# A change to a kernel

A Trainium2 kernel in raw Bass for eight cores. Each change is traced through the code before it is run; then its result is given, and at the end why.

## The inputs

From the reference program:

~~~python
D_MODEL = 1024
BATCH = 8
SEQ = 2048
DEPTH = 4
DEC_BATCH = 128
DEC_SEQ = 4
PAST_LEN = 16384
PAGE_SIZE = 128
N_MIXERS = 2
N_CONV = (DEPTH + 1) // 2
N_POOL = DEPTH // 2
CONV_W = 3
POOL_WINDOWS = (2, 4, 8, 16)
N_POOL_GROUPS = len(POOL_WINDOWS)
POOL_GROUP = D_MODEL // N_POOL_GROUPS
POOL_HIST = max(POOL_WINDOWS) - 1
D_FF = 2816
N_NORMS = 6
EPS = 1e-6
kernel_name = "macaron_conv_pool_hybrid_step"
def setup_inputs(seed: int = 0) -> dict:
    key = jax.random.key(seed)
    ks = jax.random.split(key, 14)
    f32 = jnp.float32
    nrm = lambda k, shape, sc: jax.random.normal(k, shape, f32) * sc
    return {
        "x_prompt": nrm(ks[0], (BATCH, SEQ, D_MODEL), 1.0),
        "x_sample": nrm(ks[1], (DEC_BATCH, DEC_SEQ, D_MODEL), 1.0),
        "state_conv": nrm(ks[2], (N_CONV, DEC_BATCH, CONV_W - 1, D_MODEL), 1.0),
        "state_pool": nrm(ks[3], (N_POOL, DEC_BATCH, POOL_HIST, D_MODEL), 1.0),
        "norm_gains": 1.0 + nrm(ks[4], (DEPTH, N_NORMS, D_MODEL), 0.1),
        "ffn_w_gate": nrm(ks[5], (DEPTH, 2, D_MODEL, D_FF), D_MODEL ** -0.5),
        "ffn_w_up": nrm(ks[6], (DEPTH, 2, D_MODEL, D_FF), D_MODEL ** -0.5),
        "ffn_w_down": nrm(ks[7], (DEPTH, 2, D_FF, D_MODEL), D_FF ** -0.5),
        "conv_w_in": nrm(ks[8], (N_CONV, D_MODEL, 3 * D_MODEL), D_MODEL ** -0.5),
        "conv_kernel": nrm(ks[9], (N_CONV, CONV_W, D_MODEL), CONV_W ** -0.5),
        "conv_w_out": nrm(ks[10], (N_CONV, D_MODEL, D_MODEL), D_MODEL ** -0.5),
        "pool_w_group": nrm(ks[11], (N_POOL, N_POOL_GROUPS, POOL_GROUP, POOL_GROUP), POOL_GROUP ** -0.5),
        "pool_scale": 1.0 + nrm(ks[12], (N_POOL, D_MODEL), 0.1),
    }
~~~

## The kernel

This version passes the check below. Parts that the changes do not touch are left out, as marked.

~~~python
import collections
import numpy as np
import concourse.bass as bass
import concourse.mybir as mybir
from concourse.bass_utils import run_bass_kernel_spmd
F32 = mybir.dt.float32
BF16 = mybir.dt.bfloat16
AF = mybir.ActivationFunctionType
ALU = mybir.AluOpType
D = 1024
DFF = 2816
NCH = 8
NFC = 22
SEQ = 2048
NSQ = 16
NSM = NSQ * 4
NTOK = SEQ + NSM
TS = 424
NT = 5
LAST = NT - 1
NPL = SEQ - LAST * TS
HIST = 15
SW = NSQ * 19
RING = 8
SLOTW = 3072
NXS = 2
NACC = 5
EPS = 1e-6
N_CORES = 8
N_LAYERS = 4
N_SLOTS = 4 * 44 + 2 * 11 + 2 * 1
TW = NCH * TS
TABLE_NS = 1283.0
def mm_ns(w):
    return 2.4 + w / 2.4
def dve_ns(n):
    return 160.0 + n / 0.96
def act_ns(n):
    return 172.0 + n / 1.2
def pool_ns(n):
    return 154.0 + 2.27 * n
class Prog:
    def __init__(self, nc):
        self.nc = nc
        self.eng = {}
        for name in ("pe", "act", "dve", "pool", "sp"):
            self.eng[name] = dict(sem=nc.alloc_semaphore("s_" + name), count=0, waited={}, ops=[])
        self.lastw = {}
        self.readers = {}
        self.dma_cnt = {}
        self.final_tokens = {}
        self.free = {n: 0.0 for n in self.eng}
        self.est_w = collections.defaultdict(float)
        self.est_r = collections.defaultdict(float)
        self.table = "silu"
    def dma_sem(self, name):
        s = self.nc.alloc_semaphore(name)
        self.dma_cnt[s.num] = 0
        return s
    def ready(self, reads, writes):
        t = 0.0
        for r in reads:
            t = max(t, self.est_w[r])
        for w in writes:
            t = max(t, self.est_w[w], self.est_r[w])
        return t
    def op(self, eng, fn, reads=(), writes=(), cost=500.0, dma_sem=None, final=False, table=None):
        e = self.eng[eng]
        deps = {}
        def add(tok):
            if tok is None:
                return
            k = tok[0].num
            if k not in deps or deps[k][1] < tok[1]:
                deps[k] = tok
        for r in reads:
            add(self.lastw.get(r))
        for w in writes:
            add(self.lastw.get(w))
            for tok in self.readers.get(w, {}).values():
                add(tok)
        waits = []
        for k, (sem, val) in deps.items():
            if eng == "pe" and sem is e["sem"]:
                continue
            if e["waited"].get(k, 0) >= val:
                continue
            e["waited"][k] = val
            waits.append((sem, val))
        if dma_sem is not None:
            self.dma_cnt[dma_sem.num] += 16
            tok = (dma_sem, self.dma_cnt[dma_sem.num])
            inc = (dma_sem, 16)
        else:
            e["count"] += 1
            tok = (e["sem"], e["count"])
            inc = (e["sem"], 1)
        e["ops"].append((waits, fn, inc))
        start = max(self.free[eng], self.ready(reads, writes))
        if table is not None and table != self.table:
            self.table = table
            start = max(self.free[eng] + TABLE_NS, start)
        if dma_sem is not None:
            self.free[eng] = start + 60.0
        else:
            self.free[eng] = start + cost
        end = start + cost + 60.0
        for r in reads:
            self.readers.setdefault(r, {})[tok[0].num] = tok
            self.est_r[r] = max(self.est_r[r], end)
        for w in writes:
            self.lastw[w] = tok
            self.readers[w] = {}
            self.est_w[w] = end
            self.est_r[w] = 0.0
        if final:
            self.final_tokens[tok[0].num] = tok
        return tok
    def emit(self):
        nc = self.nc
        finals = list(self.final_tokens.values())
        class FirstWait:
            def __init__(self, h):
                self._h = h
                self._pend = None
            def __getattr__(self, name):
                attr = getattr(self._h, name)
                if not callable(attr):
                    return attr
                def g(*a, **k):
                    ins = attr(*a, **k)
                    if self._pend is not None and hasattr(ins, "_wait_ge"):
                        s_, v_ = self._pend
                        self._pend = None
                        ins._wait_ge(s_, v_)
                    return ins
                return g
        def replay(name, h):
            px = FirstWait(h)
            for waits, fn, inc in self.eng[name]["ops"]:
                for s, v in waits[:-1]:
                    h.wait_ge(s, v)
                px._pend = waits[-1] if waits else None
                ins = fn(px)
                assert px._pend is None
                ins.then_inc(inc[0], inc[1])
        with nc.Block() as block:
            @block.tensor
            def _(h):
                replay("pe", h)
            @block.scalar
            def _(h):
                replay("act", h)
            @block.vector
            def _(h):
                replay("dve", h)
            @block.gpsimd
            def _(h):
                replay("pool", h)
            @block.sync
            def _(h):
                replay("sp", h)
                for s, v in finals:
                    h.wait_ge(s, v)
class Chain:
    def __init__(self):
        self.items = collections.deque()
    def op(self, eng, fn, reads=(), writes=(), **kw):
        self.items.append(("ops", [(eng, fn, list(reads), list(writes), kw)]))
    def group(self, ops):
        self.items.append(("ops", ops))
    def mark(self, m):
        self.items.append(("mark", m))
    def need(self, m):
        self.items.append(("need", m))
    def call(self, fn):
        self.items.append(("call", fn))
class Sched:
    SLACK = {"pe": 0.0, "act": 900.0, "dve": 1100.0, "pool": 1500.0, "sp": 4000.0}
    AHEAD = {"pe": -300.0, "act": 300.0, "dve": 300.0, "pool": 600.0, "sp": 6000.0}
    def __init__(self, P):
        self.P = P
        self.chains = []
        self.done = set()
        self.floor = 0.0
    def now(self):
        return max(self.P.free["pe"], self.floor)
    def step(self, ch, forced):
        P = self.P
        kind, what = ch.items[0]
        if kind == "mark":
            self.done.add(what)
        elif kind == "need":
            if what not in self.done:
                return False
        elif kind == "call":
            what()
        else:
            if not forced:
                eng, fn, reads, writes, kw = what[0]
                now = self.now()
                if P.ready(reads, writes) > now + self.AHEAD[eng]:
                    return False
                if eng != "pe" and P.free[eng] > now + self.SLACK[eng]:
                    return False
            for eng, fn, reads, writes, kw in what:
                P.op(eng, fn, reads, writes, **kw)
        ch.items.popleft()
        return True
    def pump(self):
        for ch in self.chains:
            while ch.items and self.step(ch, False):
                pass
        self.chains = [c for c in self.chains if c.items]
    def force(self):
        for ch in self.chains:
            if not ch.items:
                continue
            kind, what = ch.items[0]
            if kind == "need" and what not in self.done:
                continue
            self.floor = max(self.floor, self.start_of(ch))
            assert self.step(ch, True)
            self.pump()
            return
        assert False, [c.items[0] for c in self.chains if c.items]
    def require(self, marker):
        self.pump()
        while marker not in self.done:
            self.force()
    def flush(self):
        self.pump()
        while self.chains:
            self.force()
def build_program():
    nc = bass.Bass("TRN2", target_bir_lowering=False)
    P = Prog(nc)
    S = Sched(P)
    x_in = nc.dram_tensor("x_in", [NT, 128, TW], F32, kind="ExternalInput").ap()
    sconv = nc.dram_tensor("sconv", [2, 128, NCH * NSQ * 2], F32, kind="ExternalInput").ap()
    spool = nc.dram_tensor("spool", [2, 128, NCH * SW], F32, kind="ExternalInput").ap()
    sold = nc.dram_tensor("sold", [2, NSQ, HIST, D], F32, kind="ExternalInput").ap()
    wstream = nc.dram_tensor("wstream", [N_SLOTS, 128, SLOTW], F32, kind="ExternalInput").ap()
    params_d = nc.dram_tensor("params", [128, 256], F32, kind="ExternalInput").ap()
    y_o = nc.dram_tensor("y_o", [NT, 128, TW], F32, kind="ExternalOutput").ap()
    cs_p = nc.dram_tensor("cs_p", [2, 128, NCH * 2], F32, kind="ExternalOutput").ap()
    cs_s = nc.dram_tensor("cs_s", [2, 128, NCH * NSQ * 2], F32, kind="ExternalOutput").ap()
    ps_p = nc.dram_tensor("ps_p", [2, 128, NCH * HIST], F32, kind="ExternalOutput").ap()
    ps_n = nc.dram_tensor("ps_n", [2, 128, NCH * NSM], F32, kind="ExternalOutput").ap()
    ps_old = nc.dram_tensor("ps_old", [2, NSQ, HIST - 4, D], F32, kind="ExternalOutput").ap()
    xd = nc.dram_tensor("xd", [NT, 128, TW], F32, kind="Internal").ap()
    hT = nc.alloc_sbuf_tensor("hT", [128, NT, NCH, TS], BF16)
    acc = nc.alloc_sbuf_tensor("acc", [128, NACC, TW], F32)
    accb = acc.bitcast(BF16).reshape([128, NACC, 2, NCH, TS])
    acc4 = acc.reshape([128, NACC, NCH, TS])
    xs = nc.alloc_sbuf_tensor("xs", [128, NXS, NCH, TS], F32)
    ring = nc.alloc_sbuf_tensor("ring", [128, RING, SLOTW], BF16)
    gt = nc.alloc_sbuf_tensor("gt", [128, 2, 4, TS], BF16)
    sa = nc.alloc_sbuf_tensor("sa", [128, 2, TS], F32)
    rs = nc.alloc_sbuf_tensor("rs", [128, NXS, TS], F32)
    params = nc.alloc_sbuf_tensor("params_sb", [128, 256], F32)
    ones_bf = nc.alloc_sbuf_tensor("ones_bf", [128, 128], BF16)
    epst = nc.alloc_sbuf_tensor("epst", [128, 2], F32)
    ZW = 2 + NPL + NSQ * 6
    zfw = nc.alloc_sbuf_tensor("zf", [128, 2 * ZW], F32)
    zf = [zfw[:, i * ZW:(i + 1) * ZW] for i in range(2)]
    tb = nc.alloc_sbuf_tensor("tb", [128, 2, TS], F32)
    zc = nc.alloc_sbuf_tensor("zc", [128, NCH, 2], F32)
    chist = nc.alloc_sbuf_tensor("chist", [128, NCH, NSQ * 2], F32)
    poolh = nc.alloc_sbuf_tensor("poolh", [128, NCH, HIST], F32)
    pw = nc.alloc_sbuf_tensor("pw", [128, 2048], BF16)
    samp = nc.alloc_sbuf_tensor("samp", [128, NCH * NSM], F32)
    psamp = samp[:, :].rearrange("p (c k) -> p c k", c=NCH)
    csamp = samp[:, 0:NCH * NSQ * 2].rearrange("p (c k) -> p c k", c=NCH)
    invc = nc.alloc_sbuf_tensor("invc", [128, 4, 16], F32)
    tmpf = nc.alloc_sbuf_tensor("tmpf", [128, 2, 16], F32)
    psa = [nc.alloc_psum_tensor(f"psa{i}", [128, 512], F32) for i in range(4)]
    pso = [nc.alloc_psum_tensor(f"pso{i}", [128, 512], F32) for i in range(3)]
    pss = nc.alloc_psum_tensor("pss", [128, 512], F32)
    ring_sem = [P.dma_sem(f"ring{i}") for i in range(RING)]
    xl_sem = [P.dma_sem(f"xl{i}") for i in range(NXS)]
    xst_sem = [P.dma_sem(f"xst{i}") for i in range(NXS)]
    us_sem = [P.dma_sem(f"us{i}") for i in range(2)]
    misc_sem = P.dma_sem("misc")
    chist_sem = P.dma_sem("chist")
# ... lines 286 to 292 left out
    def next_psa():
        i = cnt["psa"] % 4
        cnt["psa"] += 1
        return i
    def next_pso():
        i = cnt["pso"] % 3
        cnt["pso"] += 1
        return i
    SUBS = []
# ... lines 302 to 305 left out
    HALVES = [tuple(range((NT + 1) // 2)), tuple(range((NT + 1) // 2, NT))]
    LATE = [tuple(range(NT // 2)), tuple(range(NT // 2, NT))]
# ... lines 308 to 312 left out
    for si, (kind, l, s_) in enumerate(SUBS):
# ... lines 314 to 322 left out
    def issue_slots(upto):
        while ws["issued"] < min(upto, len(order)):
            i = ws["issued"]
            s = i % RING
            P.op("pool", lambda g, s=s, i=i: g.dma_start(out=ring[:, s, :], in_=wstream[order[i]]),
                 writes=[("slot", s)], dma_sem=ring_sem[s], cost=9000.0)
            ws["issued"] += 1
    def release(idxs):
        ws["rel"].update(idxs)
        while ws["ptr"] in ws["rel"]:
            ws["rel"].discard(ws["ptr"])
            ws["ptr"] += 1
        issue_slots(ws["ptr"] + RING)
    acc_free = collections.deque(range(NACC))
    acc_n = {"freed": 0, "taken": 0}
    def acc_take():
        if not acc_free:
            S.require(("accfree", acc_n["freed"]))
        return acc_free.popleft()
    def acc_give(a):
        acc_free.append(a)
        S.done.add(("accfree", acc_n["freed"]))
        acc_n["freed"] += 1
    def akeys(a, lo=0, hi=TW):
        return [("acc", a, c) for c in range(lo // TS, (hi - 1) // TS + 1)]
    def hkeys(t, cs=range(NCH)):
        return [("h", c, t) for c in cs]
    def xkeys(s, cs=range(NCH)):
        return [("xs", s, c) for c in cs]
    def gcol(l, n, c):
        return (l * 6 + n) * 8 + c
    def v4(ap):
        return ap.rearrange("p (s k) -> p s k", k=4)
    def npr_of(t):
        return TS if t < LAST else NPL
    def wid(t):
        return TS if t < LAST else NPL + NSM
    P.op("sp", lambda h: h.dma_start(out=params[:], in_=params_d), writes=[("params",)], dma_sem=misc_sem, cost=3000.0)
    P.op("dve", lambda v: v.memset(ones_bf[:], 1.0), writes=[("ones",)], cost=100.0)
    P.op("dve", lambda v: v.memset(epst[:, 0:1], EPS), writes=[("eps",)], cost=100.0)
# ... lines 363 to 369 left out
    amap = {}
    def ch_square(ch, src_fn, skeys_fn, t):
        w = wid(t)
        for half in range(2):
            cs = range(half * 4, half * 4 + 4)
            ch.op("act", lambda a, half=half: a.activation(out=hT[:, t, half * 4:half * 4 + 4, 0:w], in_=src_fn(half), func=AF.Square),
                  reads=skeys_fn(cs), writes=hkeys(t, cs), cost=act_ns(4 * w))
    def ch_stats(ch, t, s, half):
        w = wid(t)
        def f(pe):
            for c in range(NCH):
                mm = pe.matmul(pss[:, 0:w], lhsT=ones_bf[:], rhs=hT[:, t, c, 0:w], start=(c == 0), stop=(c == NCH - 1))
            return mm
        sc = (4.0 if half else 1.0) / D
        ei = 1 if half else 0
        ch.group([
            ("pe", f, hkeys(t) + [("ones",)], [("pss",)], dict(cost=8 * mm_ns(w))),
            ("act", lambda a: a.activation(out=pss[:, 0:w], in_=pss[:, 0:w], func=AF.Ln, scale=sc, bias=epst[:, ei:ei + 1]),
             [("pss",), ("eps",)], [("pss",)], dict(cost=act_ns(w) + 65.0, table="lnexp")),
            ("act", lambda a: a.activation(out=rs[:, s, 0:w], in_=pss[:, 0:w], func=AF.Exp, scale=-0.5),
             [("pss",)], [("rs", s)], dict(cost=act_ns(w), table="lnexp")),
        ])
    def ch_post(ch, l, n, t, s, a_of, half, split):
        w = wid(t)
        ch_square(ch, lambda hf: acc4[:, a_of(), hf * 4:hf * 4 + 4, 0:w], lambda cs: [("accof", t, c) for c in cs], t)
        ch_stats(ch, t, s, half)
        for hf in range(2):
            for c in range(hf * 4, hf * 4 + 4):
                gc_ = gcol(l, n, c)
                ch.op("dve", lambda v, c=c, gc_=gc_: v.scalar_tensor_tensor(
                    out=acc4[:, a_of(), c, 0:w], in0=acc4[:, a_of(), c, 0:w], scalar=params[:, gc_:gc_ + 1], in1=rs[:, s, 0:w],
                    op0=ALU.mult, op1=ALU.mult),
                    reads=[("accof", t, c), ("rs", s), ("params",)], writes=[("accof", t, c)], cost=dve_ns(w) + 40.0)
            cs = range(hf * 4, hf * 4 + 4)
            eng = "dve" if (split and hf == 1) else "pool"
            ch.op(eng, lambda g_, hf=hf: g_.tensor_tensor(
                out=xs[:, s, hf * 4:hf * 4 + 4, 0:w], in0=xs[:, s, hf * 4:hf * 4 + 4, 0:w], in1=acc4[:, a_of(), hf * 4:hf * 4 + 4, 0:w], op=ALU.add),
                reads=xkeys(s, cs) + [("accof", t, c) for c in cs], writes=xkeys(s, cs), cost=dve_ns(4 * w) if eng == "dve" else pool_ns(4 * w))
    def ch_pre(ch, l, n, t, s):
        w = wid(t)
        ch_square(ch, lambda hf: xs[:, s, hf * 4:hf * 4 + 4, 0:w], lambda cs: xkeys(s, cs), t)
        ch_stats(ch, t, s, False)
        for c in range(NCH):
            gc_ = gcol(l, n, c)
            ch.op("dve", lambda v, c=c, gc_=gc_: v.scalar_tensor_tensor(
                out=hT[:, t, c, 0:w], in0=xs[:, s, c, 0:w], scalar=params[:, gc_:gc_ + 1], in1=rs[:, s, 0:w],
                op0=ALU.mult, op1=ALU.mult),
                reads=[("xs", s, c), ("rs", s), ("params",)], writes=[("h", c, t)], cost=dve_ns(w) + 40.0)
    def ch_pool(ch, l, si, t, s, a_of):
        j = l // 2
        npr = npr_of(t)
        W = HIST + npr
        UW = 2 * W
        smp = t == LAST
        U = [0, UW] if not smp else [0, 0]
        A0 = 2 * UW if not smp else UW
        AW = 2 * max(W, SW)
        H = [A0 + AW, A0 + AW + 2 * SW]
        acf = lambda lo, n: acc[:, a_of(), lo:lo + n]
        pair = lambda lo, w_: acf(lo, 2 * w_).rearrange("p (i k) -> p i k", k=w_)
        zfl = lambda n, w_: zfw[:, 0:n].rearrange("p (i k) -> p i k", k=w_)
        aw = lambda lo, hi: [("accof", t, c) for c in range(lo // TS, (hi - 1) // TS + 1)]
        uk = lambda i: ("pu", t, i)
        ak = ("pa", t)
        hk = lambda i: ("phs", t, i)
        zk = [("zf", 0), ("zf", 1)]
        if t > 0:
            ch.need(("winend", si, t - 1))
        else:
            ch.op("dve", lambda v: v.memset(poolh[:], 0.0), writes=[("poolh", g) for g in range(4)], cost=130.0)
        if smp:
            for g in range(2):
                ch.op("sp", lambda h, g=g: h.dma_start(out=acf(H[g], 2 * SW), in_=spool[j, :, g * 2 * SW:(g + 1) * 2 * SW]),
                      writes=[hk(g)] + aw(H[g], H[g] + 2 * SW), dma_sem=us_sem[g], cost=3000.0)
        def windows(src, srck, dst2, tot, w, wn):
            sh = 1
            i = 0
            while sh < w:
                dst, dk = dst2[i % 2]
                lo = 2 * sh - 1
                ch.op("pool", lambda g_, dst=dst, src=src, lo=lo, sh=sh, tot=tot: g_.tensor_tensor(
                    out=dst()[:, :, lo:tot], in0=src()[:, :, lo:tot], in1=src()[:, :, lo - sh:tot - sh], op=ALU.add),
                    reads=srck, writes=dk, cost=pool_ns(2 * tot))
                src, srck = dst, dk
                sh *= 2
                i += 1
            return src, srck
        for g in range(4):
            w = 2 << g
            ui = g % 2
            u = lambda ui=ui: pair(U[ui], W)
            first = aw(U[ui], U[ui] + UW) if g < 2 else []
            uks = [uk(ui if not smp else 0)]
            ch.op("pool", lambda g_, u=u, g=g: g_.tensor_copy(out=u()[:, :, 0:HIST], in_=poolh[:, 2 * g:2 * g + 2, :]),
                  reads=[("poolh", g)], writes=uks + first, cost=260.0)
            for i in range(2):
                c = 2 * g + i
                gc_ = gcol(l, 2, c)
                ch.op("dve", lambda v, u=u, i=i, c=c, gc_=gc_, npr=npr: v.scalar_tensor_tensor(
                    out=u()[:, i, HIST:HIST + npr], in0=xs[:, s, c, 0:npr], scalar=params[:, gc_:gc_ + 1], in1=rs[:, s, 0:npr],
                    op0=ALU.mult, op1=ALU.mult),
                    reads=[("xs", s, c), ("rs", s), ("params",)], writes=uks, cost=dve_ns(npr) + 40.0)
            ch.op("pool", lambda g_, u=u, g=g, npr=npr: g_.tensor_copy(out=poolh[:, 2 * g:2 * g + 2, :], in_=u()[:, :, npr:npr + HIST]),
                  reads=uks, writes=[("poolh", g)], cost=260.0)
            firsta = aw(A0, A0 + AW) if g == 0 else []
            A = lambda: pair(A0, W)
            B = lambda: zfl(UW, W)
            if g == 0:
                ch.op("pool", lambda g_, A=A, u=u, W=W: g_.tensor_tensor(out=A()[:, :, 1:W], in0=u()[:, :, 1:W], in1=u()[:, :, 0:W - 1], op=ALU.add),
                      reads=uks, writes=[ak] + firsta, cost=pool_ns(2 * W))
                win, wk = A, [ak]
            else:
                win, wk = windows(u, uks, [(A, [ak]), (B, zk)], W, w, 2)
            ch.op("dve", lambda v, win=win, u=u, g=g, w=w, npr=npr: v.scalar_tensor_tensor(
                out=hT[:, t, 2 * g:2 * g + 2, 0:npr], in0=win()[:, :, HIST:HIST + npr], scalar=1.0 / w, in1=u()[:, :, HIST:HIST + npr],
                op0=ALU.mult, op1=ALU.subtract),
                reads=wk + uks, writes=hkeys(t, (2 * g, 2 * g + 1)), cost=dve_ns(2 * npr))
            if t == 0:
                for i in range(2):
                    ch.op("dve", lambda v, win=win, g=g, i=i: v.tensor_tensor(out=tmpf[:, i, 0:HIST], in0=win()[:, i, HIST:2 * HIST], in1=invc[:, g, 0:HIST], op=ALU.mult),
                          reads=wk + [("invc", g)], writes=[("tmpf", i)], cost=120.0)
                    ch.op("dve", lambda v, u=u, g=g, i=i: v.tensor_tensor(out=hT[:, t, 2 * g + i, 0:HIST], in0=tmpf[:, i, 0:HIST], in1=u()[:, i, HIST:2 * HIST], op=ALU.subtract),
                          reads=[("tmpf", i)] + uks, writes=[("h", 2 * g + i, t)], cost=120.0)
            if smp:
                hb = g % 2
                us = lambda hb=hb: pair(H[hb], SW)
                usk = [hk(hb)]
                us4 = lambda hb=hb, i=0: acf(H[hb] + i * SW, SW).rearrange("p (s k) -> p s k", k=19)
                for i in range(2):
                    c = 2 * g + i
                    gc_ = gcol(l, 2, c)
                    ch.op("dve", lambda v, us4=us4, i=i, c=c, gc_=gc_: v.scalar_tensor_tensor(
                        out=us4(i=i)[:, :, HIST:19], in0=v4(xs[:, s, c, NPL:NPL + NSM]), scalar=params[:, gc_:gc_ + 1], in1=v4(rs[:, s, NPL:NPL + NSM]),
                        op0=ALU.mult, op1=ALU.mult),
                        reads=[("xs", s, c), ("rs", s), ("params",)] + usk, writes=usk, cost=250.0)
                    ch.op("act", lambda a, us4=us4, i=i, c=c: a.activation(out=v4(psamp[:, c, :]), in_=us4(i=i)[:, :, HIST:19], func=AF.Copy),
                          reads=usk, writes=[("samp",)], cost=260.0)
                As = lambda: pair(A0, SW)
                Bs = lambda: zfl(2 * SW, SW)
                wins, wsk = windows(us, usk, [(As, [ak]), (Bs, zk)], SW, w, 2)
                for i in range(2):
                    c = 2 * g + i
                    ch.op("dve", lambda v, wins=wins, us4=us4, i=i, c=c, w=w: v.scalar_tensor_tensor(
                        out=v4(hT[:, t, c, NPL:NPL + NSM]), in0=wins()[:, i, :].rearrange("p (s k) -> p s k", k=19)[:, :, HIST:19], scalar=1.0 / w,
                        in1=us4(i=i)[:, :, HIST:19], op0=ALU.mult, op1=ALU.subtract),
                        reads=wsk + usk, writes=[("h", c, t)], cost=250.0)
                if g + 2 < 4:
                    g2 = g + 2
                    ch.op("sp", lambda h, g2=g2, hb=hb: h.dma_start(out=acf(H[hb], 2 * SW), in_=spool[j, :, g2 * 2 * SW:(g2 + 1) * 2 * SW]),
                          writes=usk, dma_sem=us_sem[hb], cost=3000.0)
        ch.mark(("winend", si, t))
        wsk_all = [uk(0), uk(1), ak, hk(0), hk(1)]
        for dc in range(NCH):
            g, dsub = dc // 2, dc % 2
            box = {}
            def fp(pe, g=g, dsub=dsub, box=box):
                for cc in range(2):
                    o_ = (g * 2 + cc) * 256 + dsub * 128
                    mm = pe.matmul(pso[box["io"]][:, 0:wid(t)], lhsT=pw[:, o_:o_ + 128], rhs=hT[:, t, 2 * g + cc, 0:wid(t)],
                                   start=(cc == 0), stop=(cc == 1))
                return mm
            sc = 240 + j * 8 + dc
            ch.items.append(("pool_out", (box, fp, g, dc, sc, t, a_of, wsk_all)))
        if smp:
            ch.op("sp", lambda h: h.dma_start(out=ps_n[j], in_=samp[:, :]),
                  reads=[("samp",)], dma_sem=psn_sem, final=True, cost=3000.0)
            ch.op("sp", lambda h: h.dma_start(out=ps_p[j], in_=poolh[:].rearrange("p c k -> p (c k)")),
                  reads=[("poolh", g) for g in range(4)], dma_sem=psp_sem, final=True, cost=3000.0)
    def resolve(keys):
        out = []
        for k in keys:
            out.append(("acc", amap[k[1]], k[2]) if k[0] == "accof" else k)
        return out
    def start_of(ch):
        kind, what = ch.items[0]
        if kind != "ops":
            return 0.0
        eng, fn, reads, writes, kw = what[0]
        return max(P.ready(resolve(reads), resolve(writes)), P.free[eng]) - S.AHEAD[eng]
    S.start_of = start_of
    step0 = S.step
    def step(ch, forced):
        kind, what = ch.items[0]
        if kind == "pool_out":
            box, fp, g, dc, sc, t, a_of, wsk_all = what
            io = cnt["pso"] % 3
            reads = hkeys(t, (2 * g, 2 * g + 1)) + [("pw",)]
            if not forced:
                if P.ready(reads, [("pso", io)]) > S.now() - 300.0 or P.free["act"] > S.now() + 900.0:
                    return False
            box["io"] = next_pso()
            P.op("pe", fp, reads=reads, writes=[("pso", io)], cost=2 * mm_ns(wid(t)))
            a = a_of()
            P.op("act", lambda e, io=io, dc=dc, sc=sc, a=a: e.activation(out=acc4[:, a, dc, 0:wid(t)], in_=pso[io][:, 0:wid(t)], func=AF.Copy, scale=params[:, sc:sc + 1]),
                 reads=[("pso", io), ("params",)], writes=[("acc", a, dc)] + wsk_all, cost=act_ns(wid(t)) + 30.0)
            ch.items.popleft()
            return True
        if kind == "ops":
            ch.items[0] = ("ops", [(e_, f_, resolve(r_), resolve(w_), k_) for e_, f_, r_, w_, k_ in what])
            ok = step0(ch, forced)
            if not ok:
                ch.items[0] = ("ops", what)
            return ok
        return step0(ch, forced)
    S.step = step
    def make_chain(si, t):
        kind, l, s_ = SUBS[si] if si >= 0 else (None, 0, 0)
        ch = Chain()
        w = wid(t)
        k = cnt["chain"]
        cnt["chain"] += 1
        s = k % NXS
        if k >= NXS:
            ch.need(("chain", k - NXS))
        src = x_in if si <= 0 else xd
        ch.op("sp", lambda h: h.dma_start(out=xs[:, s, :, :], in_=src[t].rearrange("p (c k) -> p c k", c=NCH)),
              reads=[("xd", t)] if si > 0 else [], writes=xkeys(s), dma_sem=xl_sem[s], cost=8000.0)
        hold = {}
        def a_of():
            return hold["a"]
        def take():
            hold["a"] = amap[t]
        if si >= 0:
            ch.need(("fin", si, t))
            ch.call(take)
            nxt = SUBS[si + 1] if si + 1 < len(SUBS) else None
            to_pool = nxt is not None and nxt[0] == "pool"
            n = 3 if kind == "conv" else (1 if s_ == 0 else 5)
            ch_post(ch, l, n, t, s, a_of, kind == "ffn", not to_pool)
            if to_pool:
                ch_square(ch, lambda hf: xs[:, s, hf * 4:hf * 4 + 4, 0:w], lambda cs: xkeys(s, cs), t)
                ch_stats(ch, t, s, False)
                ch_pool(ch, l, si + 1, t, s, a_of)
                ch_post(ch, l, 3, t, s, a_of, False, False)
                si += 1
                nxt = SUBS[si + 1]
            def give():
                acc_give(amap[t])
                del amap[t]
            ch.call(give)
            dst = xd if nxt is not None else y_o
            ch.op("sp", lambda h: h.dma_start(out=dst[t].rearrange("p (c k) -> p c k", c=NCH), in_=xs[:, s, :, :]),
                  reads=xkeys(s), writes=[("xd", t)], dma_sem=xst_sem[s], final=nxt is None, cost=8000.0)
        else:
            nxt = SUBS[0]
        if nxt is not None:
            nk, nl, ns = nxt
            ch_pre(ch, nl, 2 if nk == "conv" else (0 if ns == 0 else 4), t, s)
            ch.mark(("h", si + 1, t))
        ch.mark(("chain", k))
        S.chains.append(ch)
    outs = collections.deque()
    def run_outs(n):
        for _ in range(min(n, len(outs))):
            outs.popleft()()
            S.pump()
    def slot_ready(idx):
        while ws["issued"] <= idx:
            assert outs, ("slot not loaded", idx, ws)
            run_outs(1)
    def ffn(si, groups):
        kind, l, s_ = SUBS[si]
# ... lines 632 to 643 left out
        for ui, (b0, gi, t, closes) in enumerate(units):
            u = ui % 2
            G = groups[gi]
# ... lines 647 to 649 left out
            for jj in range(G):
# ... lines 651 to 655 left out
                ia, ib = next_psa(), next_psa()
                def fa(pe, s, i, off, t=t, w=w):
                    for k in range(NCH):
                        mm = pe.matmul(psa[i][:, 0:w], lhsT=ring[:, s, off + k * 128:off + (k + 1) * 128],
                                       rhs=hT[:, t, k, 0:w], start=(k == 0), stop=(k == NCH - 1))
                    return mm
# ... lines 662 to 671 left out
            for c in range(NCH):
                def out(c=c, gi=gi, t=t, u=u, G=G, slots=slots, b0=b0, closes=closes, w=w):
# ... lines 674 to 676 left out
                    io = next_pso()
                    def fo(pe):
                        for jj in range(G):
                            mm = pe.matmul(pso[io][:, 0:w], lhsT=ring[:, slots[jj], 2048 + c * 128:2048 + (c + 1) * 128],
                                           rhs=gt[:, u, jj, 0:w], start=(jj == 0), stop=(jj == G - 1))
                        return mm
# ... lines 683 to 694 left out
                outs.append(out)
    def conv(si):
        kind, l, s_ = SUBS[si]
        j = l // 2
# ... lines 699 to 701 left out
        P.op("sp", lambda h: h.dma_start(out=chist[:].rearrange("p c k -> p (c k)"), in_=sconv[j]), writes=[("chist",)], dma_sem=chist_sem, cost=3000.0)
        P.op("dve", lambda v: v.memset(zc[:], 0.0), writes=[("zc", c) for c in range(NCH)], cost=100.0)
        zn = 0
        for hi, ts in enumerate(HALVES):
            b0 = base[si] + hi * 11
            bslot = {}
            def b2(c, t):
                return accb[:, bslot[t], (t - ts[0]) % 2, c, 0:wid(t)]
            def b2key(c, t):
                return ("acc", bslot[t], ((t - ts[0]) % 2) * 4 + c // 2)
# ... lines 712 to 724 left out
                P.op("sp", lambda h: h.dma_start(out=cs_s[j], in_=samp[:, 0:NCH * NSQ * 2]), reads=[("samp",)], dma_sem=css_sem, final=True, cost=3000.0)
                P.op("sp", lambda h: h.dma_start(out=cs_p[j], in_=zc[:].rearrange("p c k -> p (c k)")), reads=[("zc", c) for c in range(NCH)], dma_sem=csp_sem, final=True, cost=3000.0)
            slot_ready(b0 + 10)
            wslots = [(b0 + 8 + i) % RING for i in range(3)]
            for t in ts:
# ... lines 730 to 732 left out
                for dc in range(NCH):
                    io = next_pso()
                    def fw(pe, dc=dc, io=io, w=w, bs=[b2(cc, t) for cc in range(NCH)], wslots=wslots):
                        for cc in range(NCH):
                            mm = pe.matmul(pso[io][:, 0:w], lhsT=ring[:, wslots[cc // 3], (cc % 3) * 1024 + dc * 128:(cc % 3) * 1024 + (dc + 1) * 128],
                                           rhs=bs[cc], start=(cc == 0), stop=(cc == NCH - 1))
                        return mm
# ... lines 740 to 749 left out
    def conv_step(j, c, t, s, zi, bb, bk, kcol):
        w = wid(t)
        npr = npr_of(t)
# ... lines 753 to 757 left out
        zk = ("zf", zi)
# ... lines 759 to 765 left out
        for bank, bkey, off in ((psa[ic], ("psa", ic), 1024), (psa[iv], ("psa", iv), 2048), (pso[io], ("pso", io), 0)):
            def fm(pe, bank=bank, off=off):
                for k in range(NCH):
                    mm = pe.matmul(bank[:, 0:w], lhsT=ring[:, s, off + k * 128:off + (k + 1) * 128], rhs=hT[:, t, k, 0:w],
                                   start=(k == 0), stop=(k == NCH - 1))
                return mm
# ... lines 772 to 809 left out
        P.op("sp", lambda h, j=j: h.dma_start(out=ps_old[j], in_=sold[j, :, 4:HIST, :]), dma_sem=h2h_sem, final=True, cost=3000.0)
    for si, (kind, l, s_) in enumerate(SUBS):
# ... lines 812 to 819 left out
def _kblock(w):
    return w.reshape(8, 128, w.shape[1]).transpose(1, 0, 2).reshape(128, 8 * w.shape[1])
# ... lines 822 to 848 left out
def build_params(norm_gains, conv_kernel, pool_scale):
    pr = np.zeros((128, 256), np.float32)
    pr[:, 0:192] = norm_gains.reshape(24, 8, 128).transpose(2, 0, 1).reshape(128, 192)
    pr[:, 192:240] = conv_kernel.reshape(6, 8, 128).transpose(2, 0, 1).reshape(128, 48)
    pr[:, 240:256] = pool_scale.reshape(2, 8, 128).transpose(2, 0, 1).reshape(128, 16)
    return pr
_NC_CACHE = {}
def kernel(x_prompt, x_sample, state_conv, state_pool, norm_gains, ffn_w_gate, ffn_w_up, ffn_w_down,
# ... lines 857 to 869 left out
        sp = np.zeros((2, 128, NCH, NSQ, 19), np.float32)
# ... lines 871 to 878 left out
    R = res.results
# ... lines 880 to 898 left out
~~~

## The check

Each version is built for the chip and then run in the instruction-level simulator with its race detector on. The run must end, and the outputs must be finite and agree with the reference within bounds. A version can fail by a data race, a semaphore race, a deadlock, NaN or inf, wrong values, a read of memory that it has not written, or a refusal by the build. The simulator fills memory that was never written with NaN and refuses most reads of bytes that still belong to an earlier tile.

## Change 1, to the kernel above

~~~diff
--- before.py
+++ after.py
@@ -23,14 +23,15 @@
 SW = NSQ * 19
 RING = 8
 SLOTW = 3072
-NXS = 2
-NACC = 5
+NBIG = 7
+NRS = 3
 EPS = 1e-6
 N_CORES = 8
 N_LAYERS = 4
 N_SLOTS = 4 * 44 + 2 * 11 + 2 * 1
 TW = NCH * TS
 TABLE_NS = 1283.0
+LOAD_NS = 11000.0
 def mm_ns(w):
     return 2.4 + w / 2.4
 def dve_ns(n):
@@ -175,14 +176,17 @@
         self.items.append(("need", m))
     def call(self, fn):
         self.items.append(("call", fn))
+    def take(self, box):
+        self.items.append(("take", box))
 class Sched:
-    SLACK = {"pe": 0.0, "act": 900.0, "dve": 1100.0, "pool": 1500.0, "sp": 4000.0}
+    SLACK = {"pe": 0.0, "act": 1200.0, "dve": 2200.0, "pool": 3000.0, "sp": 4000.0}
     AHEAD = {"pe": -300.0, "act": 300.0, "dve": 300.0, "pool": 600.0, "sp": 6000.0}
     def __init__(self, P):
         self.P = P
         self.chains = []
         self.done = set()
         self.floor = 0.0
+        self.free_slots = None
     def now(self):
         return max(self.P.free["pe"], self.floor)
     def step(self, ch, forced):
@@ -217,7 +221,7 @@
             if not ch.items:
                 continue
             kind, what = ch.items[0]
-            if kind == "need" and what not in self.done:
+            if (kind == "need" and what not in self.done) or (kind == "take" and not self.free_slots):
                 continue
             self.floor = max(self.floor, self.start_of(ch))
             assert self.step(ch, True)
@@ -250,14 +254,13 @@
     ps_old = nc.dram_tensor("ps_old", [2, NSQ, HIST - 4, D], F32, kind="ExternalOutput").ap()
     xd = nc.dram_tensor("xd", [NT, 128, TW], F32, kind="Internal").ap()
     hT = nc.alloc_sbuf_tensor("hT", [128, NT, NCH, TS], BF16)
-    acc = nc.alloc_sbuf_tensor("acc", [128, NACC, TW], F32)
-    accb = acc.bitcast(BF16).reshape([128, NACC, 2, NCH, TS])
-    acc4 = acc.reshape([128, NACC, NCH, TS])
-    xs = nc.alloc_sbuf_tensor("xs", [128, NXS, NCH, TS], F32)
+    acc = nc.alloc_sbuf_tensor("acc", [128, NBIG, TW], F32)
+    accb = acc.bitcast(BF16).reshape([128, NBIG, 2, NCH, TS])
+    acc4 = acc.reshape([128, NBIG, NCH, TS])
     ring = nc.alloc_sbuf_tensor("ring", [128, RING, SLOTW], BF16)
     gt = nc.alloc_sbuf_tensor("gt", [128, 2, 4, TS], BF16)
     sa = nc.alloc_sbuf_tensor("sa", [128, 2, TS], F32)
-    rs = nc.alloc_sbuf_tensor("rs", [128, NXS, TS], F32)
+    rs = nc.alloc_sbuf_tensor("rs", [128, NRS, TS], F32)
     params = nc.alloc_sbuf_tensor("params_sb", [128, 256], F32)
     ones_bf = nc.alloc_sbuf_tensor("ones_bf", [128, 128], BF16)
     epst = nc.alloc_sbuf_tensor("epst", [128, 2], F32)
@@ -278,8 +281,8 @@
     pso = [nc.alloc_psum_tensor(f"pso{i}", [128, 512], F32) for i in range(3)]
     pss = nc.alloc_psum_tensor("pss", [128, 512], F32)
     ring_sem = [P.dma_sem(f"ring{i}") for i in range(RING)]
-    xl_sem = [P.dma_sem(f"xl{i}") for i in range(NXS)]
-    xst_sem = [P.dma_sem(f"xst{i}") for i in range(NXS)]
+    xl_sem = [P.dma_sem(f"xl{i}") for i in range(NBIG)]
+    xst_sem = [P.dma_sem(f"xst{i}") for i in range(NBIG)]
     us_sem = [P.dma_sem(f"us{i}") for i in range(2)]
     misc_sem = P.dma_sem("misc")
     chist_sem = P.dma_sem("chist")
@@ -333,8 +336,9 @@
             ws["rel"].discard(ws["ptr"])
             ws["ptr"] += 1
         issue_slots(ws["ptr"] + RING)
-    acc_free = collections.deque(range(NACC))
-    acc_n = {"freed": 0, "taken": 0}
+    acc_free = collections.deque(range(NBIG))
+    S.free_slots = acc_free
+    acc_n = {"freed": 0}
     def acc_take():
         if not acc_free:
             S.require(("accfree", acc_n["freed"]))
@@ -347,8 +351,8 @@
         return [("acc", a, c) for c in range(lo // TS, (hi - 1) // TS + 1)]
     def hkeys(t, cs=range(NCH)):
         return [("h", c, t) for c in cs]
-    def xkeys(s, cs=range(NCH)):
-        return [("xs", s, c) for c in cs]
+    def okeys(box, cs=range(NCH)):
+        return [("of", box, c) for c in cs]
     def gcol(l, n, c):
         return (l * 6 + n) * 8 + c
     def v4(ap):
@@ -389,46 +393,60 @@
             ("act", lambda a: a.activation(out=rs[:, s, 0:w], in_=pss[:, 0:w], func=AF.Exp, scale=-0.5),
              [("pss",)], [("rs", s)], dict(cost=act_ns(w), table="lnexp")),
         ])
-    def ch_post(ch, l, n, t, s, a_of, half, split):
+    def ch_post(ch, l, n, t, s, A, X, half, keep=False):
         w = wid(t)
-        ch_square(ch, lambda hf: acc4[:, a_of(), hf * 4:hf * 4 + 4, 0:w], lambda cs: [("accof", t, c) for c in cs], t)
+        ch_square(ch, lambda hf: acc4[:, A["a"], hf * 4:hf * 4 + 4, 0:w], lambda cs: okeys(A, cs), t)
         ch_stats(ch, t, s, half)
         for hf in range(2):
             for c in range(hf * 4, hf * 4 + 4):
                 gc_ = gcol(l, n, c)
                 ch.op("dve", lambda v, c=c, gc_=gc_: v.scalar_tensor_tensor(
-                    out=acc4[:, a_of(), c, 0:w], in0=acc4[:, a_of(), c, 0:w], scalar=params[:, gc_:gc_ + 1], in1=rs[:, s, 0:w],
+                    out=acc4[:, A["a"], c, 0:w], in0=acc4[:, A["a"], c, 0:w], scalar=params[:, gc_:gc_ + 1], in1=rs[:, s, 0:w],
                     op0=ALU.mult, op1=ALU.mult),
-                    reads=[("accof", t, c), ("rs", s), ("params",)], writes=[("accof", t, c)], cost=dve_ns(w) + 40.0)
+                    reads=[("of", A, c), ("rs", s), ("params",)], writes=[("of", A, c)], cost=dve_ns(w) + 40.0)
             cs = range(hf * 4, hf * 4 + 4)
-            eng = "dve" if (split and hf == 1) else "pool"
+            eng = "dve" if hf == 1 else "pool"
             ch.op(eng, lambda g_, hf=hf: g_.tensor_tensor(
-                out=xs[:, s, hf * 4:hf * 4 + 4, 0:w], in0=xs[:, s, hf * 4:hf * 4 + 4, 0:w], in1=acc4[:, a_of(), hf * 4:hf * 4 + 4, 0:w], op=ALU.add),
-                reads=xkeys(s, cs) + [("accof", t, c) for c in cs], writes=xkeys(s, cs), cost=dve_ns(4 * w) if eng == "dve" else pool_ns(4 * w))
-    def ch_pre(ch, l, n, t, s):
+                out=acc4[:, X["a"], hf * 4:hf * 4 + 4, 0:w], in0=acc4[:, X["a"], hf * 4:hf * 4 + 4, 0:w],
+                in1=acc4[:, A["a"], hf * 4:hf * 4 + 4, 0:w], op=ALU.add),
+                reads=okeys(X, cs) + okeys(A, cs), writes=okeys(X, cs), cost=dve_ns(4 * w) if eng == "dve" else pool_ns(4 * w))
+        if not keep:
+            ch.call(lambda: acc_give(A["a"]))
+    def ch_load(ch, t, src):
+        X = {}
+        ch.take(X)
+        ch.op("sp", lambda h: h.dma_start(out=acc4[:, X["a"], :, :], in_=src[t].rearrange("p (c k) -> p c k", c=NCH)),
+              reads=[("xd", t)] if src is xd else [], writes=okeys(X), dma_sem=lambda: xl_sem[X["a"]], cost=LOAD_NS)
+        return X
+    def ch_store(ch, t, X, dst):
+        ch.op("sp", lambda h: h.dma_start(out=dst[t].rearrange("p (c k) -> p c k", c=NCH), in_=acc4[:, X["a"], :, :]),
+              reads=okeys(X), writes=[("xd", t)], dma_sem=lambda: xst_sem[X["a"]], final=dst is y_o, cost=10000.0)
+    def ch_pre(ch, l, n, t, s, X):
         w = wid(t)
-        ch_square(ch, lambda hf: xs[:, s, hf * 4:hf * 4 + 4, 0:w], lambda cs: xkeys(s, cs), t)
+        ch_square(ch, lambda hf: acc4[:, X["a"], hf * 4:hf * 4 + 4, 0:w], lambda cs: okeys(X, cs), t)
         ch_stats(ch, t, s, False)
         for c in range(NCH):
             gc_ = gcol(l, n, c)
             ch.op("dve", lambda v, c=c, gc_=gc_: v.scalar_tensor_tensor(
-                out=hT[:, t, c, 0:w], in0=xs[:, s, c, 0:w], scalar=params[:, gc_:gc_ + 1], in1=rs[:, s, 0:w],
+                out=hT[:, t, c, 0:w], in0=acc4[:, X["a"], c, 0:w], scalar=params[:, gc_:gc_ + 1], in1=rs[:, s, 0:w],
                 op0=ALU.mult, op1=ALU.mult),
-                reads=[("xs", s, c), ("rs", s), ("params",)], writes=[("h", c, t)], cost=dve_ns(w) + 40.0)
-    def ch_pool(ch, l, si, t, s, a_of):
+                reads=[("of", X, c), ("rs", s), ("params",)], writes=[("h", c, t)], cost=dve_ns(w) + 40.0)
+        ch.call(lambda: acc_give(X["a"]))
+    def ch_pool(ch, l, si, t, s, A, X):
         j = l // 2
         npr = npr_of(t)
         W = HIST + npr
         UW = 2 * W
         smp = t == LAST
         U = [0, UW] if not smp else [0, 0]
+        a_of = lambda: A["a"]
         A0 = 2 * UW if not smp else UW
         AW = 2 * max(W, SW)
         H = [A0 + AW, A0 + AW + 2 * SW]
         acf = lambda lo, n: acc[:, a_of(), lo:lo + n]
         pair = lambda lo, w_: acf(lo, 2 * w_).rearrange("p (i k) -> p i k", k=w_)
         zfl = lambda n, w_: zfw[:, 0:n].rearrange("p (i k) -> p i k", k=w_)
-        aw = lambda lo, hi: [("accof", t, c) for c in range(lo // TS, (hi - 1) // TS + 1)]
+        aw = lambda lo, hi: [("of", A, c) for c in range(lo // TS, (hi - 1) // TS + 1)]
         uk = lambda i: ("pu", t, i)
         ak = ("pa", t)
         hk = lambda i: ("phs", t, i)
@@ -466,20 +484,20 @@
                 c = 2 * g + i
                 gc_ = gcol(l, 2, c)
                 ch.op("dve", lambda v, u=u, i=i, c=c, gc_=gc_, npr=npr: v.scalar_tensor_tensor(
-                    out=u()[:, i, HIST:HIST + npr], in0=xs[:, s, c, 0:npr], scalar=params[:, gc_:gc_ + 1], in1=rs[:, s, 0:npr],
+                    out=u()[:, i, HIST:HIST + npr], in0=acc4[:, X["a"], c, 0:npr], scalar=params[:, gc_:gc_ + 1], in1=rs[:, s, 0:npr],
                     op0=ALU.mult, op1=ALU.mult),
-                    reads=[("xs", s, c), ("rs", s), ("params",)], writes=uks, cost=dve_ns(npr) + 40.0)
+                    reads=[("of", X, c), ("rs", s), ("params",)], writes=uks, cost=dve_ns(npr) + 40.0)
             ch.op("pool", lambda g_, u=u, g=g, npr=npr: g_.tensor_copy(out=poolh[:, 2 * g:2 * g + 2, :], in_=u()[:, :, npr:npr + HIST]),
                   reads=uks, writes=[("poolh", g)], cost=260.0)
             firsta = aw(A0, A0 + AW) if g == 0 else []
-            A = lambda: pair(A0, W)
-            B = lambda: zfl(UW, W)
+            WA = lambda: pair(A0, W)
+            WB = lambda: zfl(UW, W)
             if g == 0:
-                ch.op("pool", lambda g_, A=A, u=u, W=W: g_.tensor_tensor(out=A()[:, :, 1:W], in0=u()[:, :, 1:W], in1=u()[:, :, 0:W - 1], op=ALU.add),
+                ch.op("pool", lambda g_, WA=WA, u=u, W=W: g_.tensor_tensor(out=WA()[:, :, 1:W], in0=u()[:, :, 1:W], in1=u()[:, :, 0:W - 1], op=ALU.add),
                       reads=uks, writes=[ak] + firsta, cost=pool_ns(2 * W))
-                win, wk = A, [ak]
+                win, wk = WA, [ak]
             else:
-                win, wk = windows(u, uks, [(A, [ak]), (B, zk)], W, w, 2)
+                win, wk = windows(u, uks, [(WA, [ak]), (WB, zk)], W, w, 2)
             ch.op("dve", lambda v, win=win, u=u, g=g, w=w, npr=npr: v.scalar_tensor_tensor(
                 out=hT[:, t, 2 * g:2 * g + 2, 0:npr], in0=win()[:, :, HIST:HIST + npr], scalar=1.0 / w, in1=u()[:, :, HIST:HIST + npr],
                 op0=ALU.mult, op1=ALU.subtract),
@@ -499,9 +517,9 @@
                     c = 2 * g + i
                     gc_ = gcol(l, 2, c)
                     ch.op("dve", lambda v, us4=us4, i=i, c=c, gc_=gc_: v.scalar_tensor_tensor(
-                        out=us4(i=i)[:, :, HIST:19], in0=v4(xs[:, s, c, NPL:NPL + NSM]), scalar=params[:, gc_:gc_ + 1], in1=v4(rs[:, s, NPL:NPL + NSM]),
+                        out=us4(i=i)[:, :, HIST:19], in0=v4(acc4[:, X["a"], c, NPL:NPL + NSM]), scalar=params[:, gc_:gc_ + 1], in1=v4(rs[:, s, NPL:NPL + NSM]),
                         op0=ALU.mult, op1=ALU.mult),
-                        reads=[("xs", s, c), ("rs", s), ("params",)] + usk, writes=usk, cost=250.0)
+                        reads=[("of", X, c), ("rs", s), ("params",)] + usk, writes=usk, cost=250.0)
                     ch.op("act", lambda a, us4=us4, i=i, c=c: a.activation(out=v4(psamp[:, c, :]), in_=us4(i=i)[:, :, HIST:19], func=AF.Copy),
                           reads=usk, writes=[("samp",)], cost=260.0)
                 As = lambda: pair(A0, SW)
@@ -517,6 +535,8 @@
                     g2 = g + 2
                     ch.op("sp", lambda h, g2=g2, hb=hb: h.dma_start(out=acf(H[hb], 2 * SW), in_=spool[j, :, g2 * 2 * SW:(g2 + 1) * 2 * SW]),
                           writes=usk, dma_sem=us_sem[hb], cost=3000.0)
+            if g == 3:
+                ch.call(lambda: acc_give(X["a"]))
         ch.mark(("winend", si, t))
         wsk_all = [uk(0), uk(1), ak, hk(0), hk(1)]
         for dc in range(NCH):
@@ -538,8 +558,11 @@
     def resolve(keys):
         out = []
         for k in keys:
-            out.append(("acc", amap[k[1]], k[2]) if k[0] == "accof" else k)
+            out.append(("acc", k[1]["a"], k[2]) if k[0] == "of" else k)
         return out
+    def lazy(kw):
+        d = kw.get("dma_sem")
+        return dict(kw, dma_sem=d()) if callable(d) else kw
     def start_of(ch):
         kind, what = ch.items[0]
         if kind != "ops":
@@ -550,6 +573,12 @@
     step0 = S.step
     def step(ch, forced):
         kind, what = ch.items[0]
+        if kind == "take":
+            if not acc_free:
+                return False
+            what["a"] = acc_free.popleft()
+            ch.items.popleft()
+            return True
         if kind == "pool_out":
             box, fp, g, dc, sc, t, a_of, wsk_all = what
             io = cnt["pso"] % 3
@@ -565,7 +594,7 @@
             ch.items.popleft()
             return True
         if kind == "ops":
-            ch.items[0] = ("ops", [(e_, f_, resolve(r_), resolve(w_), k_) for e_, f_, r_, w_, k_ in what])
+            ch.items[0] = ("ops", [(e_, f_, resolve(r_), resolve(w_), lazy(k_)) for e_, f_, r_, w_, k_ in what])
             ok = step0(ch, forced)
             if not ok:
                 ch.items[0] = ("ops", what)
@@ -575,47 +604,42 @@
     def make_chain(si, t):
         kind, l, s_ = SUBS[si] if si >= 0 else (None, 0, 0)
         ch = Chain()
-        w = wid(t)
         k = cnt["chain"]
         cnt["chain"] += 1
-        s = k % NXS
-        if k >= NXS:
-            ch.need(("chain", k - NXS))
-        src = x_in if si <= 0 else xd
-        ch.op("sp", lambda h: h.dma_start(out=xs[:, s, :, :], in_=src[t].rearrange("p (c k) -> p c k", c=NCH)),
-              reads=[("xd", t)] if si > 0 else [], writes=xkeys(s), dma_sem=xl_sem[s], cost=8000.0)
-        hold = {}
-        def a_of():
-            return hold["a"]
-        def take():
-            hold["a"] = amap[t]
-        if si >= 0:
+        s = k % NRS
+        if k >= NRS:
+            ch.need(("chain", k - NRS))
+        if si < 0:
+            X = ch_load(ch, t, x_in)
+            nxt = SUBS[0]
+        else:
+            A = {}
             ch.need(("fin", si, t))
-            ch.call(take)
+            ch.call(lambda: A.update(a=amap.pop(t)))
+            if k >= 2:
+                ch.need(("x", k - 2))
+            X = ch_load(ch, t, xd if si else x_in)
             nxt = SUBS[si + 1] if si + 1 < len(SUBS) else None
-            to_pool = nxt is not None and nxt[0] == "pool"
             n = 3 if kind == "conv" else (1 if s_ == 0 else 5)
-            ch_post(ch, l, n, t, s, a_of, kind == "ffn", not to_pool)
-            if to_pool:
-                ch_square(ch, lambda hf: xs[:, s, hf * 4:hf * 4 + 4, 0:w], lambda cs: xkeys(s, cs), t)
+            if nxt is not None and nxt[0] == "pool":
+                ch_post(ch, l, n, t, s, A, X, True, keep=True)
+                ch_store(ch, t, X, xd)
+                ch_square(ch, lambda hf, X=X: acc4[:, X["a"], hf * 4:hf * 4 + 4, 0:wid(t)], lambda cs, X=X: okeys(X, cs), t)
                 ch_stats(ch, t, s, False)
-                ch_pool(ch, l, si + 1, t, s, a_of)
-                ch_post(ch, l, 3, t, s, a_of, False, False)
+                ch_pool(ch, l, si + 1, t, s, A, X)
+                ch.mark(("x", k))
+                X = ch_load(ch, t, xd)
+                ch_post(ch, l, 3, t, s, A, X, False)
                 si += 1
                 nxt = SUBS[si + 1]
-            def give():
-                acc_give(amap[t])
-                del amap[t]
-            ch.call(give)
-            dst = xd if nxt is not None else y_o
-            ch.op("sp", lambda h: h.dma_start(out=dst[t].rearrange("p (c k) -> p c k", c=NCH), in_=xs[:, s, :, :]),
-                  reads=xkeys(s), writes=[("xd", t)], dma_sem=xst_sem[s], final=nxt is None, cost=8000.0)
-        else:
-            nxt = SUBS[0]
+            else:
+                ch_post(ch, l, n, t, s, A, X, kind == "ffn")
+            ch_store(ch, t, X, xd if nxt is not None else y_o)
         if nxt is not None:
             nk, nl, ns = nxt
-            ch_pre(ch, nl, 2 if nk == "conv" else (0 if ns == 0 else 4), t, s)
+            ch_pre(ch, nl, 2 if nk == "conv" else (0 if ns == 0 else 4), t, s, X)
             ch.mark(("h", si + 1, t))
+        ch.mark(("x", k))
         ch.mark(("chain", k))
         S.chains.append(ch)
     outs = collections.deque()
~~~

### Trace

1. The diff in order. `NXS`/`NACC` become `NBIG = 7` and `NRS = 3`. `SLACK` grows. A `take` item is added, and `force` skips it when nothing is free. `xs` goes and `acc` has seven slots. `rs` has three. `xl_sem`/`xst_sem` become one per slot. `xkeys` becomes `okeys(box)`. `ch_post` uses boxes A and X, puts its second add on DVE, and may keep A. `ch_load` and `ch_store` are new. `ch_pre` gives X back. `ch_pool` reads X and gives it back at `g == 3`. `resolve`, `lazy` and `step` read boxes. `make_chain` is rewritten.

2. SBUF bytes per partition, with TS=424, TW=3392, NPL=352, ZW=450. hT 33920, acc 7*13568=94976, ring 49152, gt 6784, sa 3392, rs 5088, params 1024, ones 256, epst 8, zf 3600, tb 3392, zc 64, chist 1024, poolh 480, pw 4096, samp 2048, invc 256, tmpf 128. The sum is 209688. The Trainium skill's SBUF page gives about 208 KiB usable. That leaves about 3,100 bytes, more than small alignment padding needs. PSUM is unchanged at 4+3+1=8 banks.

3. Are the boxes bound when they are used? `("of", box, c)` contains a dict and cannot be hashed, but `step` and `start_of` both call `resolve` before `P.ready` or `P.op` looks a key up. X["a"] is set by `take`, which precedes the load in the same chain. A["a"] is set by `A.update(a=amap.pop(t))`, after `need(("fin", si, t))`. Instruction lambdas run later, in `emit`, so a rebound X would be dangerous. `make_chain` does rebind X in the pool case, but the square there has `X=X`, and the helpers hold their own parameters. `dma_sem=lambda: xl_sem[X["a"]]` is called by `lazy` before `P.op` reads `.num`.

4. Slot reuse while a store is in flight. Take slot 3 as X: the load writes ("acc",3,0..7), the adds rewrite them, and `ch_store` reads all eight, entering its xst token in `readers`. `ch_pre` reads, then `acc_give` frees the slot number only. The next writer of any ("acc",3,c), be it a load, an `out` or a pool window through `aw`, adds every reader token, so it waits for the store's full 16. A conv half with one tile in a slot touches keys 0..3 only; keys 4..7 keep the old tokens until a full load writes them. No overlap remains.

5. DRAM tile xd. For a pool sub the chain stores X to xd, gives X, then takes a free slot again and loads xd into it. The store has `writes=[("xd", t)]` and the load has `reads=[("xd", t)]` because `src is xd`. The DMA page says queue order does not order a dependent DMA, and that the completion semaphore must be waited on; `P.op` makes exactly that wait. The second store writes ("xd", t) and waits for the load as reader. At si=0 the source is `x_in`, since `xd if si else x_in`, so xd is never read unwritten.

6. Semaphores per slot. Could two loads on `xl_sem[3]` be in flight? The second waits for the readers and last writer of its keys, each of which is the first load itself or followed it. A second store from slot 3 reads keys whose new contents waited for the first store. Thus 16, 32, 48 arrive one DMA at a time on each.

7. Last tile: w=352+64=416, while load and store move 424 columns. Columns 416..423 of X are filled by the load itself, because the whole slot is written. Sharing slots with `acc` therefore exposes no foreign bytes to the store.

8. The pool tile inside A. Non-sample: W=439, UW=878, A0=1756, end 2634. Sample: W=367, A0=734, H=[1468,2076], end 2684. Both are below 3392. `zfl(UW, W)` takes 878 of 900 columns. A is kept by `keep=True` until the second `ch_post`. `pool_out` writes ("acc", a, dc) plus `wsk_all`, so it waits for window readers under their other names. X is given after the g=3 sample reads, which stand before the `call`; the earlier store is still among its readers.

9. Three chains at once. `rs` slot k%3 is protected by `need(("chain", k - NRS))`. `poolh`, `zf` and the windows follow `("winend", si, t-1)`, and are keyed. `pss` stays inside a group, so a second chain cannot enter it midway. The DVE add reads two fp32 SBUF tensors at partition 0, output SBUF: legal, with equal start quadrants.

10. Can slots run out for ever? In an ffn each tile holds one A or its successor, five in all, leaving two. `need(("x", k - 2))` allows two X holders. In a pool chain x is marked before the second take, so tiles 1, 2, 3 might want three. Run tiles: chain 1 holds its second X, chain 2 its first, chain 3 waits. Chain 2 drops X and chain 3 takes it. Chain 2 then waits, but chain 1 needs nothing more, and gives A1 and X1. `pump` visits chain 2 before chain 4, so chain 2 is served. The oldest chain always moves.

11. `acc_take` waits for a give marker, then does `popleft`. Could a chain take the slot inside the same `pump`, leaving the deque empty? In the pool case main finds nothing free for N1 only with A2,A3,A4,N0 and three X held, so chains 2, 3 and 4 all have theirs and none is at `take`. The next give, A2 or X3, then reaches main.

12. Conv adds two b slots. If both were taken before chain 0 had passed `ch_pre`, X0 could go to chain 2 and satisfy the marker, and the build would stop. Where conv takes its slots is in left-out lines, so this stays a residual risk. In its second half, O0..O3, one b and two X make seven, and O4 waits for O0, which its chain gives before X.

13. Since each wait refers to an earlier operation in one linear program, the device streams have no cycle. `amap.pop` comes after fin and before the next h, so the next sub's entry is not disturbed.

14. Weighing: races, semaphores, uninitialised bytes and space close. The riskiest new access is the reload of X from xd after its slot was given away; `reads=[("xd", t)] if src is xd else []` together with the store's `writes=[("xd", t)]` closes it. The build-time slot contention of step 12 is the main remaining doubt. The forecast is a pass.

Verdict before the run: it passes the check (chance of passing: 81 in 100).

### Result

The version passed the check. It also gave the right result on a Trainium2 chip.

## Why change 1 passed

A near version failed with a data race:

~~~text
RaceCondition: Single-core race (core 0)
WRITE(acc) without proper synchronization with prior op READ(acc) which is Activation instruction #744, but this WRITE is only synchronized with Activation instructions through #743. The current op is SDMA packets on HWDGE queue of SP (qSPDynamicHW) engines 0,1,2,3,4,5,6,7,8,9,10,11,12,13,14,15 (#49 on engine 0).
Prior Instruction I-26519 : ACT Activation wait:S[s_pool]>=145 out=[dt.bfloat16@hT_set+6784:[[16960, 128], [1, 1696]]] in=[dt.float32@acc_set+10176:[[23744, 128], [1, 1696]], 0, 1, 0] func=ActivationFunctionType.Square  update:S[s_act]++1
[cut]
~~~

From that version to this one:

~~~diff
--- before.py
+++ after.py
@@ -625,5 +625,5 @@
                 ch_post(ch, l, n, t, s, A, X, True, keep=True)
                 ch_store(ch, t, X, xd)
-                ch_square(ch, lambda hf: acc4[:, X["a"], hf * 4:hf * 4 + 4, 0:wid(t)], lambda cs: okeys(X, cs), t)
+                ch_square(ch, lambda hf, X=X: acc4[:, X["a"], hf * 4:hf * 4 + 4, 0:wid(t)], lambda cs, X=X: okeys(X, cs), t)
                 ch_stats(ch, t, s, False)
                 ch_pool(ch, l, si + 1, t, s, A, X)
~~~

Slot numbers are fixed during scheduling, but the instruction lambdas run later, in `emit`, at `ins = fn(px)`. In the pool branch `make_chain` binds `X` twice: before `ch_post(..., keep=True)` and again at `X = ch_load(ch, t, xd)` after `ch_pool`. The square's `lambda hf` between them is the one lambda written directly in `make_chain` that runs in `emit` and needs the first box. `lambda hf, X=X:` freezes it. The other uses sit in helpers whose parameters are never rebound.

Without the default, the near version read `X["a"]` of the second box. Its keys stayed on the first, because `skeys_fn(cs)` is called while the chain is built. Address and tokens then disagreed.

The message fits: ACT #744 is a Square of 1696 = 4*424 columns at `acc` offset 10176 = 3*3392, so slot 3, first half. It writes `hT` at 6784 = 2*3392, so tile 2. An SP DMA writes `acc` but is synchronized only through #743. That DMA is likely the load into the second box; the message does not name its source line. The square would also have taken its statistics from the wrong slot (wrong values: not run).

The deciding rule is Python's late binding together with `P.op` ordering by keys alone; both come from the code. The reload itself stays ordered through `("xd", t)`.

The trace in hindsight. The forecast was right. Step 3 decided it: it names the rebound `X`, says lambdas run in `emit`, and closes on `X=X`. Step 14 nevertheless ranks the reload from `xd` as riskiest; the near run failed at the square instead.

Step 4 is false in "keys 4..7 keep the old tokens until a full load writes them": an `out` writes `("acc", a, c)` for each of the eight c too, and takes the same waits. The byte sum recounts to 209688, with about 3,100 left.

Step 11 does not close: a pool chain that gives X at `g == 3` also takes again later in the same chain, and only pacing separates the two. Step 12 rests on left-out conv lines. The passing build settles both doubts for this schedule only.

To carry over. When a change turns fixed buffers into boxes resolved at scheduling while instruction lambdas run later, check each lambda for a name that its enclosing function rebinds, and that its address and its dependency keys come from the same box.
